# A change to a kernel

A Trainium2 kernel in Tile for eight cores. Each change is traced through the code before it is run; then its result is given, and at the end why.

## The inputs

From the reference program:

~~~python
D_MODEL = 1024
BATCH = 1
SEQ = 1024
DEPTH = 2
PLE_DIM = 256
GRID_W = 64
N_MIXERS = 2
N_A_LAYERS = (DEPTH + 1) // 2
N_B_LAYERS = DEPTH // 2
SG_CHUNK = 128
SG_INNER = 2 * D_MODEL
SG_GROUPS = 8
NA_HEAD_DIM = 64
NA_HEADS = D_MODEL // NA_HEAD_DIM
NA_WIN_ROWS = 8
NA_WIN_COLS = 16
NA_COL_BLOCK = 16
NA_KEY_COLS = NA_COL_BLOCK + NA_WIN_COLS
FFN_HIDDEN = ((8 * D_MODEL // 3 + 127) // 128) * 128
CONV_WIDTH = 3
DEEPNORM_ALPHA = (2 * DEPTH) ** 0.25
DEEPNORM_BETA = (8 * DEPTH) ** -0.25
LN_EPS = 1e-5
NEG_INF = -1e30
kernel_name = "hybrid_gmlp_natten_convffn_deepnorm_encoder"
_first_inputs = setup_float32
_narrow_inputs = setup_float32
~~~

The reference program's inputs, by name, type and shape, before any split over the cores:

~~~text
x: bfloat16 [1, 1024, 1024]
p: bfloat16 [2, 1, 1024, 256]
sg_w_in: bfloat16 [1, 1024, 4096]
sg_b_in: bfloat16 [1, 4096]
sg_ln_g: bfloat16 [1, 2048]
sg_ln_b: bfloat16 [1, 2048]
sg_w_s: bfloat16 [1, 8, 128, 128]
sg_b_s: bfloat16 [1, 8, 128]
sg_w_out: bfloat16 [1, 2048, 1024]
sg_b_out: bfloat16 [1, 1024]
na_w_qkv: bfloat16 [1, 1024, 3072]
na_b_qkv: bfloat16 [1, 3072]
na_rpb: bfloat16 [1, 16, 15, 31]
na_w_o: bfloat16 [1, 1024, 1024]
na_b_o: bfloat16 [1, 1024]
ln1_g: bfloat16 [2, 1024]
ln1_b: bfloat16 [2, 1024]
ln2_g: bfloat16 [2, 1024]
ln2_b: bfloat16 [2, 1024]
ffn_w_up: bfloat16 [2, 1024, 5632]
ffn_b_up: bfloat16 [2, 5632]
ffn_conv_w: bfloat16 [2, 3, 5632]
ffn_conv_b: bfloat16 [2, 5632]
ffn_w_down: bfloat16 [2, 2816, 1024]
ffn_b_down: bfloat16 [2, 1024]
ple_w_proj: bfloat16 [2, 256, 1024]
ple_w_gate: bfloat16 [2, 1024, 1024]
ple_b_gate: bfloat16 [2, 1024]
~~~

## The kernel

This version passes the check below. Parts that the changes do not touch are left out, as marked.

~~~python
import numpy as np
import concourse.bass as bass
import concourse.tile as tile
from concourse import mybir
from concourse.libnrt import (
    TRN2_NUM_CORES_PER_NODE,
    PhysicalAddress,
    get_dma_mask_from_physical,
    logical_to_physical_core_id,
)
BF = mybir.dt.bfloat16
F32 = mybir.dt.float32
A = mybir.ActivationFunctionType
OP = mybir.AluOpType
ET = mybir.EngineType
RG = [list(range(8))]
D = 1024
H = 1408
MT = 11
EPS = 1e-5
ALPHA = 4.0 ** 0.25
RING = 19
NODE = TRN2_NUM_CORES_PER_NODE
ALL = ("core_a", "core_b", "hbm")
def input_shard_spec():
    return {
        "x": (None, ("core_a", "core_b"), None),
        "p": (None, None, ALL, None),
        "sg_ln_g": (None, "hbm"),
        "sg_ln_b": (None, "hbm"),
        "sg_w_s": (None, "hbm", None, None),
        "sg_b_s": (None, "hbm", None),
        "sg_w_out": (None, "hbm", None),
        "na_rpb": (None, ALL, None, None),
        "ffn_w_down": (None, "hbm", None),
    }
class Target:
    def __init__(self, arm, rank):
        logical = arm.logical - arm.logical % 8 + rank
        phys = logical_to_physical_core_id(logical, arm.node_id_4 & 1, trn_type="TRN2")
        self.pa = PhysicalAddress.from_phys(phys)
        self.mask = get_dma_mask_from_physical(arm.pa.phys, phys)
def kernel(tc, ins, outs):
    nc = tc.nc
    V, S, G, PE, SP = nc.vector, nc.scalar, nc.gpsimd, nc.tensor, nc.sync
    pid = nc.partition_id()
    s = pid % 2
    def pool(**kw):
        p = tc.sbuf_pool(**kw)
        return p
    with tc.sbuf_pool(name="const", bufs=1) as cp, \
# ... lines 52 to 55 left out
        def bank(name, shape=(128, 512), dt=F32):
            return ps.tile(list(shape), dt, name=name, tag="bank")
        st_recv = cp.tile([128, 2, 2], F32, name="st_recv")
        xe = [cp.tile([128, 2, 8, 130], BF, name=f"xe{l}") for l in range(2)]
        halo = [cp.tile([128, 4, 8], BF, name=f"halo{l}") for l in range(2)]
        part_recv = [cp.tile([128, D], BF, name=f"prt{i}") for i in range(3)]
        qT = cp.tile([128, 8, 128], BF, name="qT")
        kT = cp.tile([128, 8, 128], BF, name="kT")
        vT = cp.tile([128, 8, 128], BF, name="vT")
        og = cp.tile([128, 8, 128], BF, name="og")
        yx = cp.tile([128, 2, 512], BF, name="yx")
# ... lines 67 to 85 left out
        def ph(i, n, off=0):
            if off == 0:
                ph.cur[i] = ap.tile([128, 2304], BF, name=f"ph{i}_{ph.cnt}", tag=f"ph{i}")
                ph.cnt += 1
            return ph.cur[i][:, off:off + n]
        ph.cur, ph.cnt = {}, 0
        loads = []
        def wload(tile_ap, src, depth=3):
            d = SP.dma_start(out=tile_ap, in_=src)
            if len(loads) >= depth:
                tc.add_manual_dep(
                    d.ins, loads[-depth].ins.name,
                    mybir.DependencyInfo(mybir.DependencyClass.Sync, mybir.DependencyReason.DATA),
                    reason="pace")
            loads.append(d)
            return d
        idf_np = np.eye(128, dtype=np.float32)
        id_t = nc.inline_tensor(idf_np, name="ident_tbl")
        idf = cp.tile([128, 128], F32, name="idf")
# ... lines 105 to 109 left out
        rows = {}
        rowt = cp.tile([128, D], BF, name="rowt")
        wz = cp.tile([128, 512], BF, name="wz")
        V.memset(wz[:], 0.0)
        V.memset(rowt[:], 0.0)
        bupt = cp.tile([128, 2, H], BF, name="bupt")
        V.memset(bupt[:], 0.0)
        eflag_t = cp.tile([128, 2, 4], BF, name="eflag")
        V.memset(eflag_t[:], 0.0)
        selr = cp.tile([128, 8, 128], BF, name="selr")
        def warm(n, after=None):
            scr = bank("warm")
            for _ in range(n):
                mm = PE.matmul(scr[:], wz[:, 0:128], wz[:], start=True, stop=True)
                if after is not None:
                    tc.add_manual_dep(
                        mm.ins, after.ins.name,
                        mybir.DependencyInfo(mybir.DependencyClass.Sync, mybir.DependencyReason.DATA),
                        reason="order")
        nhalf = cp.tile([128, 2], F32, name="nhalf")
        V.memset(nhalf[:], -0.5)
        dmy = cp.tile([128, 1], F32, name="dmy")
        S.activation(dmy[:], nhalf[:, 0:1], A.Gelu)
        ident = cp.tile([128, 128], BF, name="ident")
# ... lines 134 to 136 left out
        aident = cp.tile([128, 128], BF, name="aident")
        V.tensor_scalar(aident[:], idf[:], ALPHA, None, op0=OP.mult)
        def row(name, src, n, eng=S):
            i = len(rows)
            dst = rowt[i:i + 1, 0:n]
            if len(src.shape) == 3:
                dst = dst.rearrange("o (a b) -> o a b", a=src.shape[1])
            eng.dma_start(out=dst, in_=src)
            rows[name] = (rowt[:], selr[:, i, :])
        w_in = ins["sg_w_in"]
        Wv = []
        for i in range(4):
            t = wp.tile([128, 2, D], BF, name=f"wv{i}", tag="A", bufs=RING)
# ... lines 150 to 154 left out
        vecA = cp.tile([96, 128], BF, name="vecA")
        def vrows(t, r0, n, src, eng):
            eng.dma_start(out=t[r0:r0 + n, :], in_=src)
        vrows(vecA, 0, 8, ins["sg_b_in"][0, bass.ds(s * 1024, 1024)].rearrange("(m p) -> m p", p=128), G)
        ws_raw = ap.tile([128, 4, 128], BF, name="ws_raw")
# ... lines 160 to 166 left out
        VA = {}
# ... lines 168 to 193 left out
        sel = cp.tile([64, 8, 47], BF, name="sel")
        G.dma_start(out=sel[:].rearrange("p a b -> p (a b)"), in_=sel_t[:, :])
        msk = cp.tile([128, 32], F32, name="msk")
        G.dma_start(out=msk[:], in_=msk_t[:, :])
        rpa = cp.tile([30, 64], BF, name="rpa")
        G.memset(rpa[:], 0.0)
        rsrc = ins["na_rpb"][0].rearrange("h e d -> (h e) d")
        G.dma_start(out=rpa[:, 0:31], in_=rsrc)
        G.dma_start(out=rpa[:, 32:63], in_=rsrc)
        vecF = []
        for l in range(2):
            t = cp.tile([110, 128], BF, name=f"vecF{l}")
# ... lines 206 to 222 left out
        par = cp.tile([128, 2], F32, name="par")
        G.dma_start(out=par[:], in_=par_t[bass.ds(s, 1), :, :].rearrange("o p c -> (o p) c"))
# ... lines 225 to 233 left out
        with coll as cc:
            sem_i = [0]
            def next_sem():
                sem_i[0] += 1
                return cc.sems[sem_i[0] - 1]
            def send_partner(dst, src):
                sm = next_sem()
                for arm in tc.SwitchCoreId([ET.Pool], n=2 * NODE):
                    me = arm.logical % 8
                    t = Target(arm, me ^ 1)
                    cc.remote_dma(dst, src, remote_sem=sm, pid=t.pa.pnc, routing_id=t.pa.rid,
                                  dma_engine_mask=t.mask)
                cc.wait_inc(sm, 16, acquire=[dst])
            warm(7)
            xT = ap.tile([128, 8, 256], BF, name="xT")
# ... lines 249 to 261 left out
            pt_raw = ap.tile([128, 2, 256], BF, name="pt_raw")
# ... lines 263 to 276 left out
            st6 = tp.tile([128, 2, 2, 6], F32, name="st6")
            st = ap.tile([128, 2, 2], F32, name="st")
# ... lines 279 to 284 left out
            vA = cp.tile([128, 96], F32, name="vA")
# ... lines 286 to 288 left out
            wsT = ap.tile([128, 4, 128], BF, name="wsT")
            pw_ = bank("wsp", (128, 4, 128), BF)
            for g in range(4):
                PE.transpose(pw_[:, g, :], ws_raw[:, g, :], ident[:])
            V.tensor_copy(wsT[:], pw_[:])
            u = ph(2, 2048).rearrange("p (b m t) -> p b m t", b=2, m=8)
            for m in range(8):
                if m % 2 == 0:
                    Wu = wp.tile([128, 8, 256], BF, name=f"wu{m}", tag="A", bufs=RING)
                    for j in range(2):
                        wload(Wu[:, 4 * j:4 * j + 4, :],
                              w_in[0, j * 512:(j + 1) * 512, bass.ds(s * 1024 + m * 128, 256)]
                              .rearrange("(k p) c -> p k c", p=128))
                pu = bank(f"pu{m}", (128, 2, 128))
                for k in range(8):
                    PE.matmul(pu[:].rearrange("p b t -> p (b t)"), Wu[:, k, (m % 2) * 128:(m % 2 + 1) * 128], xT[:, k, :],
                              start=(k == 0), stop=(k == 7))
                S.activation(u[:, :, m, :], pu[:], A.Gelu, bias=vA[:, m:m + 1])
                if m % 4 == 3:
                    b = 1 - m // 4
                    V.tensor_tensor(vg[:, b, :], v[:, b, :], gB, op=OP.mult)
            Wo = []
            for i in range(4):
                t = wp.tile([128, 2, D], BF, name=f"wo{i}", tag="A", bufs=RING)
                for j in range(2):
                    k = 2 * i + j
                    wload(t[:, j, :], ins["sg_w_out"][0, k * 128:(k + 1) * 128, :])
                Wo.append(t)
            vF, Bc = [], []
            for l in range(2):
                t = cp.tile([128, 110], F32, name=f"vF{l}")
                pf = bank(f"vFp{l}", (128, 128), BF)
                PE.transpose(pf[:, 0:110], vecF[l][:], ident[0:110, 0:110])
                V.tensor_copy(t[:], pf[:, 0:110])
                c = cp.tile([128, 22], F32, name=f"Bc{l}")
                G.tensor_tensor(c[:], t[:, 0:22], t[:, 22:44], op=OP.add)
                G.tensor_tensor(c[:], c[:], t[:, 44:66], op=OP.add)
                G.tensor_tensor(c[:], c[:], t[:, 66:88], op=OP.mult)
                G.tensor_tensor(c[:], c[:], t[:, 88:110], op=OP.add)
                vF.append(t)
                Bc.append(c)
            pT = ap.tile([128, 2, 2, 128], BF, name="pT")
            ppt = bank("ppt", (128, 2, 2, 128), BF)
            for l in range(2):
                for k in range(2):
                    PE.transpose(ppt[:, l, k, :], pt_raw[:, l, k * 128:(k + 1) * 128], ident[:])
            V.tensor_copy(pT[:], ppt[:])
            mv = ap.tile([128, 2, 2], F32, name="mv")
            dm = ap.tile([128, 2], F32, name="dm")
            for b in range(2):
                V.tensor_tensor(mv[:, b, :], st[:, b, :], st_recv[:, 1 - b, :], op=OP.add)
                V.tensor_tensor(dm[:, b:b + 1], st[:, b, 0:1], st_recv[:, 1 - b, 0:1], op=OP.subtract)
            V.tensor_scalar(mv[:], mv[:], 0.5, None, op0=OP.mult)
            V.tensor_tensor(dm[:], dm[:], dm[:], op=OP.mult)
            V.tensor_scalar(dm[:], dm[:], 0.25, EPS, op0=OP.mult, op1=OP.add)
            V.tensor_tensor(dm[:], dm[:], mv[:, :, 1], op=OP.add)
            rs = ap.tile([128, 2, 2], F32, name="rs")
            G.tensor_tensor(rs[:, :, 0], dm[:], nhalf[:], op=OP.pow)
            V.scalar_tensor_tensor(rs[:, :, 1], mv[:, :, 0], -1.0, rs[:, :, 0], op0=OP.mult, op1=OP.mult)
            wr = ph(6, 2048).rearrange("p (b w g t) -> p b w g t", b=2, w=2, g=4)
            for b in (1, 0):
                V.tensor_scalar(wr[:, b, 0], wsT[:], rs[:, b, 0:1], None, op0=OP.mult)
                V.tensor_scalar(wr[:, b, 1], wsT[:], rs[:, b, 1:2], None, op0=OP.mult)
            y = ph(4, 2048).rearrange("p (b m t) -> p b m t", b=2, m=8)
            pm = {}
            for b in (1, 0):
                for q in range(2):
                    pm[b, q] = bank(f"pm{b}{q}", (128, 4, 128))
                    PE.matmul(pm[b, q][:].rearrange("p a t -> p (a t)"), rows["bs"][1],
                              rows["bs"][0][:, q * 512:(q + 1) * 512], start=True, stop=False)
                    for i in range(4):
                        m = 4 * q + i
                        g = m // 2
                        PE.matmul(pm[b, q][:, i, :], bB[:, m * 128:(m + 1) * 128], wsT[:, g, :],
                                  start=False, stop=False)
            for b in (1, 0):
                for q in range(2):
                    for i in range(4):
                        m = 4 * q + i
                        g = m // 2
                        PE.matmul(pm[b, q][:, i, :], vg[:, b, m * 128:(m + 1) * 128], wr[:, b, 0, g, :],
                                  start=False, stop=False)
                        PE.matmul(pm[b, q][:, i, :], gB[:, m * 128:(m + 1) * 128], wr[:, b, 1, g, :],
                                  start=False, stop=(i == 3))
                    V.tensor_tensor(y[:, b, 4 * q:4 * q + 4, :], pm[b, q][:], u[:, b, 4 * q:4 * q + 4, :], op=OP.mult)
            S.activation(dmy[:], u[:, 0, 7, 0:1], A.Gelu_apprx_tanh)
            def partner_part(lhs_of_k, rhs_of_k, nk, idx):
                out = ap.tile([128, D], BF, name=f"ppo{idx}", tag="ppo")
                for h in range(2):
                    pp = bank(f"pp{idx}{h}")
                    for k in range(nk):
                        PE.matmul(pp[:], lhs_of_k(k, 1), rhs_of_k(k, h), start=(k == 0), stop=(k == nk - 1))
                    if h == 0:
                        S.copy(out[:, 0:512], pp[:])
                    else:
                        V.tensor_copy(out[:, 512:1024], pp[:])
                send_partner(part_recv[idx][:], out[:])
            last_mm = [None]
            def own_part(lhs_of_k, rhs_of_k, nk, brow, resT, recv, name):
                po = [bank(f"po{name}{h}") for h in range(2)]
                last = None
                for h in range(2):
                    PE.matmul(po[h][:], brow[1], brow[0][:, h * 512:(h + 1) * 512], start=True, stop=False)
                for k in range(8):
                    PE.matmul(po[k // 4][:, (k % 4) * 128:(k % 4 + 1) * 128], resT(k), aident[:],
                              start=False, stop=False)
                for h in range(2):
                    for c0, w in (((0, 512),) if h == 0 else ((0, 256), (256, 256))):
                        fin = c0 + w == 512
                        for k in range(nk):
                            last = PE.matmul(po[h][:, c0:c0 + w], lhs_of_k(k, 0), rhs_of_k(k, h)[:, c0:c0 + w], start=False,
                                             stop=(fin and recv is None and k == nk - 1))
                        if recv is not None:
                            last = PE.matmul(po[h][:, c0:c0 + w], ident[:], recv[:, h * 512 + c0:h * 512 + c0 + w],
                                             start=False, stop=fin)
                last_mm[0] = last
                return po
            def layer_norm_T(po, gcol, bcol, dst, name, nwarm=7):
                warm(nwarm, last_mm[0])
                s6 = tp.tile([128, 4, 6], F32, name="s6")
                m2 = tp.tile([128, 2], F32, name="m2")
                for i in range(4):
                    V.bn_stats(s6[:, i, :], po[i // 2][:, (i % 2) * 256:(i % 2 + 1) * 256])
                V.bn_aggr(m2[:], s6[:])
                rr = tp.tile([128, 2], F32, name="rr")
                V.tensor_scalar(rr[:, 1:2], m2[:, 1:2], EPS, None, op0=OP.add)
                G.tensor_tensor(rr[:, 0:1], rr[:, 1:2], nhalf[:, 0:1], op=OP.pow)
                nmr = tp.tile([128, 1], F32, name="nmr")
                G.tensor_scalar(nmr[:], m2[:, 0:1], rr[:, 0:1], -1.0, op0=OP.mult, op1=OP.mult)
                xh = [tp.tile([128, 256], BF, name=f"xh{i}") for i in range(4)]
                for i in (0, 2, 1, 3):
                    src = po[i // 2][:, (i % 2) * 256:(i % 2 + 1) * 256]
                    if i < 2:
                        V.tensor_scalar(xh[i][:], src, m2[:, 0:1], rr[:, 0:1], op0=OP.subtract, op1=OP.mult)
                    else:
                        S.activation(xh[i][:], src, A.Identity, bias=nmr[:], scale=rr[:, 0:1])
                for i in (0, 2, 1, 3):
                    pt = bank(f"lnT{name}{i}", (128, 2, 128), BF)
                    for j in range(2):
                        PE.transpose(pt[:, j, :], xh[i][:, j * 128:(j + 1) * 128], ident[:])
                    for j in range(2):
                        k = 2 * i + j
                        if i != 2:
                            V.tensor_scalar(dst(k), pt[:, j, :], vA[:, gcol + k:gcol + k + 1],
                                            vA[:, bcol + k:bcol + k + 1], op0=OP.mult, op1=OP.add)
                        else:
                            S.activation(dst(k), pt[:, j, :], A.Identity, bias=vA[:, bcol + k:bcol + k + 1],
                                         scale=vA[:, gcol + k:gcol + k + 1])
            prp = bank("prp", (64, 30), BF)
            PE.transpose(prp[:], rpa[:], ident[0:30, 0:30])
            sa = sel[:]
            selx = []
            for i in range(2):
                sx = ph(i, 2048)[0:64].rearrange("p (k a b) -> p k a b", a=8, b=16)
                V.tensor_copy(sx, bass.AP(tensor=sa.tensor, offset=sa.offset + 16 * i,
                                          ap=[list(sa.ap[0]), [1, 16], [47, 8], [1, 16]]))
                selx.append(sx)
            rhs = ap.tile([64, 2, 2, 14], BF, name="rhs")
            G.memset(rhs[:, 1], -1.0e30)
            prv = prp[:].rearrange("p (h e) -> p h e", h=2)
            V.tensor_copy(rhs[0:32, 0], prv[0:32, :, 1:15])
            V.tensor_copy(rhs[32:64, 0], prv[32:64, :, 0:14])
            V.tensor_copy(rhs[0:32, 1, :, 2:10], prv[0:32, :, 3:11])
            V.tensor_copy(rhs[32:64, 1, :, 3:11], prv[32:64, :, 3:11])
            KORD = (0, 1, 4, 5, 2, 3, 6, 7)
            lhs_y = lambda k, b: y[:, b, k, :]
            rhs_o = lambda k, h: Wo[k // 2][:, k % 2, h * 512:(h + 1) * 512]
            partner_part(lhs_y, rhs_o, 8, 0)
            Tb = ap.tile([128, 1792], BF, name="Tb")[:].rearrange("p (t h i k) -> p t h i k", t=2, h=2, i=14)
            Tbv = Tb.rearrange("p t h i k -> p (t h i) k")
            for q in range(4):
                pT_ = bank(f"pTb{q}", (128, 8, 56))
                for j in range(8):
                    kc = q * 8 + j
                    PE.matmul(pT_[:, j, :], selx[(31 - kc) // 16][:, (31 - kc) % 16].rearrange("p a b -> p (a b)"), rhs[:].rearrange("p t h i -> p (t h i)"),
                              start=True, stop=True)
                mq = msk[:, q * 8:(q + 1) * 8]
                V.tensor_tensor(Tbv[:, :, q * 8:(q + 1) * 8], pT_[:].rearrange("p k x -> p x k"),
                                bass.AP(tensor=mq.tensor, offset=mq.offset, ap=[list(mq.ap[0]), [0, 56], list(mq.ap[1])]),
                                op=OP.add)
            po = own_part(lhs_y, rhs_o, 8, rows["bout"], lambda k: xT[:, k, 0:128], part_recv[0], "sg")
            def up_load(l, ci):
                pair = []
                w = 256 if ci < 5 else 128
                if ci == 5:
                    t5 = wp.tile([128, 8, 256], BF, name=f"up{l}5", tag="A", bufs=RING)
                for h in range(2):
                    if ci < 5:
                        t = wp.tile([128, 8, 256], BF, name=f"up{l}{h}{ci}", tag="A", bufs=RING)[:]
                    else:
                        t = t5[:, :, h * 128:(h + 1) * 128]
                    for j in range(2):
                        wload(t[:, 4 * j:4 * j + 4, :],
                              ins["ffn_w_up"][l, j * 512:(j + 1) * 512, bass.ds(s * H + h * 2816 + ci * 256, w)]
                              .rearrange("(k p) c -> p k c", p=128))
                    pair.append(t)
                return pair
            def dn_load(l):
                dn = []
                for i in range(6):
                    t = wp.tile([128, 2, D], BF, name=f"dn{l}{i}", tag="A", bufs=RING)
                    for j in range(2):
                        k = 2 * i + j
                        if k < MT:
                            wload(t[:, j, :], ins["ffn_w_down"][l, k * 128:(k + 1) * 128, :])
                            dn.append(t[:, j, :])
                return dn
            hT_last = [None]
            def ffn(l, po, part_idx, hook=None):
                X = xe[l]
                layer_norm_T(po, VA["l1g"] + 8 * l, VA["l1b"] + 8 * l, lambda k: X[:, 0, k, 1:129], f"f{l}")
                ed = tp.tile([128, 2, 8], BF, name="ed")
                V.tensor_copy(ed[:, 0, :], X[:, 0, :, 1])
                V.tensor_copy(ed[:, 1, :], X[:, 0, :, 128])
                sm, sh = next_sem(), next_sem()
                for arm in tc.SwitchCoreId([ET.Pool], n=2 * NODE):
# ... lines 505 to 508 left out
                    if me % 2 == 0:
                        tg = [(me - 1, 1, 0), (me - 2, 3, 0)]
                    else:
                        tg = [(me + 1, 0, 1), (me + 2, 2, 1)]
                    for dst, slot, e in tg:
# ... lines 514 to 518 left out
                    if me % 2 == 0:
                        n = (me >= 2) + (me <= 4)
                    else:
                        n = (me <= 5) + (me >= 3)
                    cc.wait_inc(sh, 8 * n, acquire=[halo[l][:]])
                cc.wait_inc(sm, 16, acquire=[X[:, 1, :, :]])
                V.scalar_tensor_tensor(X[:, 0, :, 0], X[:, 1, :, 128], podd, halo[l][:, 0, :], op0=OP.mult, op1=OP.add)
                V.scalar_tensor_tensor(X[:, 0, :, 129], X[:, 1, :, 1], peven, halo[l][:, 1, :], op0=OP.mult, op1=OP.add)
                V.scalar_tensor_tensor(X[:, 1, :, 0], X[:, 0, :, 128], peven, halo[l][:, 2, :], op0=OP.mult, op1=OP.add)
                V.scalar_tensor_tensor(X[:, 1, :, 129], X[:, 0, :, 1], podd, halo[l][:, 3, :], op0=OP.mult, op1=OP.add)
                hT = ap.tile([128, MT, 2, 128], BF, name=f"hT{l}", tag="hT")
                vf = vF[l]
                def taps(m, zz):
                    cs = []
                    for h in range(2):
                        z = zz[h]
                        col = h * 11 + m
                        t1 = tp.tile([128, 2, 128], F32, name="t1", bufs=4)
                        S.activation(t1[:], z[:, :, 1:129], A.Identity, bias=Bc[l][:, col:col + 1],
                                     scale=vf[:, 22 + col:23 + col])
                        V.scalar_tensor_tensor(t1[:], z[:, :, 0:128], vf[:, col:col + 1], t1[:], op0=OP.mult, op1=OP.add)
                        c = tp.tile([128, 2, 128], BF, name="c", bufs=4)
                        V.scalar_tensor_tensor(c[:], z[:, :, 2:130], vf[:, 44 + col:45 + col], t1[:], op0=OP.mult, op1=OP.add)
                        cs.append(c)
                    ga = tp.tile([128, 2, 128], BF, name="ga", bufs=3)
                    S.activation(ga[:], cs[0][:], A.Gelu_apprx_tanh)
                    G.tensor_tensor(hT[:, m, :, :], ga[:], cs[1][:], op=OP.mult)
                def edge(z, m, h):
                    PE.matmul(z[:, :, 0:130:129], bupt[:, h, m * 128:(m + 1) * 128],
                              eflag_t[:, l, :].rearrange("p (a b) -> p a b", a=2), start=False, stop=True)
                UG = 3
                ups = [up_load(l, 0), up_load(l, 1)]
                zg = {(m, h): bank(f"z{l}{m}{h}", (128, 2, 130)) for m in range(UG) for h in range(2)}
                W = lambda m, h, k: ups[m // 2][h][:, k, (m % 2) * 128:(m % 2 + 1) * 128]
                for k in KORD:
                    for (m, h), z in zg.items():
                        PE.matmul(z[:, 0, 1:129], W(m, h, k), X[:, 0, k, 1:129], start=(k == 0), stop=False)
                for m in range(UG):
                    for h in range(2):
                        z = zg[m, h]
                        for k in range(8):
                            PE.matmul(z[:, 1, 1:129], W(m, h, k), X[:, 1, k, 1:129], start=False, stop=False)
                        for k in range(8):
                            PE.matmul(z[:, :, 0:130:129], W(m, h, k), X[:, :, k, 0:130:129], start=False, stop=False)
                        edge(z, m, h)
                    taps(m, [zg[m, 0], zg[m, 1]])
                for m in range(UG, MT):
                    if m % 2 == 0:
                        ups.append(up_load(l, m // 2))
                    zz = []
                    for h in range(2):
                        z = bank(f"z{l}{m}{h}", (128, 2, 130))
                        for k in range(8):
                            PE.matmul(z[:], W(m, h, k), X[:, :, k, :], start=(k == 0), stop=False)
                        edge(z, m, h)
                        zz.append(z)
                    taps(m, zz)
                hT_last[0] = hT
                dn = dn_load(l)
                lk = lambda k, b: hT[:, k, b, :]
                rk = lambda k, h: dn[k][:, h * 512:(h + 1) * 512]
                partner_part(lk, rk, MT, part_idx)
                if hook is not None:
                    hook()
                return own_part(lk, rk, MT, rows[f"bd{l}"], lambda k: X[:, 0, k, 1:129], part_recv[part_idx], f"d{l}")
            po = ffn(0, po, 1)
            Wg0 = []
            for i in range(4):
                t = wp.tile([128, 2, D], BF, name=f"wg{i}", tag="A", bufs=RING)
                for j in range(2):
                    k = 2 * i + j
                    wload(t[:, j, :], ins["ple_w_gate"][0, k * 128:(k + 1) * 128, :])
                Wg0.append(t)
            Wp0 = wp.tile([128, 2, D], BF, name="wp0", tag="A", bufs=RING)
            wload(Wp0[:], ins["ple_w_proj"][0].rearrange("(k p) c -> p k c", p=128))
            hp = ap.tile([128, 8, 128], BF, name="hp0")
            for q in range(2):
                pj = bank(f"pj{q}", (128, 4, 128))
                for i in range(4):
                    m = q * 4 + i
                    for k in range(2):
                        PE.matmul(pj[:, i, :], Wp0[:, k, m * 128:(m + 1) * 128], pT[:, 0, k, :],
                                  start=(k == 0), stop=(k == 1))
                S.activation(hp[:, q * 4:(q + 1) * 4, :], pj[:], A.Copy, scale=0.5)
            S.activation(dmy[:], hT_last[0][:, MT - 1, 0, 0:1], A.Exp)
            x2T = ap.tile([128, 8, 128], BF, name="x2T")
            layer_norm_T(po, VA["l2g"], VA["l2b"], lambda k: x2T[:, k, :], "g0", 3)
            x3T = ap.tile([128, 8, 128], BF, name="x3T")
            wg = lambda k, m: Wg0[k // 2][:, k % 2, m * 128:(m + 1) * 128]
            pgs = [bank(f"pg{q}", (128, w, 128)) for q, w in enumerate((4, 2, 2))]
            for k in KORD:
                for i in range(4):
                    PE.matmul(pgs[0][:, i, :], wg(k, i), x2T[:, k, :], start=(k == 0 and i == 0), stop=False)
            for q, (m0, w) in enumerate(((0, 4), (4, 2), (6, 2))):
                for i in range(w):
                    for k in range(8):
                        if q > 0:
                            PE.matmul(pgs[q][:, i, :], wg(k, m0 + i), x2T[:, k, :], start=(k == 0 and i == 0), stop=False)
                    PE.matmul(pgs[q][:, i, :], rows["bg0"][0][:, (m0 + i) * 128:(m0 + i + 1) * 128],
                              rows["bg0"][1], start=False, stop=(i == w - 1))
                th = tp.tile([128, 4, 128], BF, name="th")
                S.activation(th[:, 0:w], pgs[q][:], A.Tanh, scale=0.5)
                tg_ = tp.tile([128, 4, 128], BF, name="tg_")
                V.scalar_tensor_tensor(tg_[:, 0:w], th[:, 0:w], 1.0, hp[:, m0:m0 + w, :], op0=OP.add, op1=OP.mult)
                V.tensor_tensor(x3T[:, m0:m0 + w, :], tg_[:, 0:w], x2T[:, m0:m0 + w, :], op=OP.add)
            def wqkv(i):
                t = wp.tile([128, 8, 256], BF, name=f"wqkv{i}", tag="A", bufs=RING)
                for j in range(2):
                    wload(t[:, 4 * j:4 * j + 4, :],
                          ins["na_w_qkv"][0, j * 512:(j + 1) * 512, i * 256:(i + 1) * 256].rearrange("(k p) c -> p k c", p=128))
                return t
            def a2a(dst, src):
                sm = next_sem()
                inc = cc.remote_dma_broadcast_einops(dst, src, remote_sem=sm, rearrange="R P S F -> S P R F")
                cc.wait_inc(sm, inc, acquire=[dst])
            def proj(w, m, t):
                pq = bank(f"pq{w}{m}", (128, 128))
                if m % 2 == 0:
                    proj.W = wqkv(w * 4 + m // 2)
                W = proj.W
                for k in range(8):
                    PE.matmul(pq[:], W[:, k, (m % 2) * 128:(m % 2 + 1) * 128], x3T[:, k, :],
                              start=(k == 0), stop=(k == 7))
                col = VA["qkb"] + w * 8 + m
                if w == 0:
                    V.tensor_scalar(t[:, m, :].rearrange("p (b r q) -> p r b q", r=2, b=4),
                                    pq[:].rearrange("p (r b q) -> p r b q", r=2, b=4), vA[:, col:col + 1], 0.125,
                                    op0=OP.add, op1=OP.mult)
                elif m % 2 == 0:
                    V.tensor_scalar(t[:, m, :], pq[:], vA[:, col:col + 1], None, op0=OP.add)
                else:
                    S.activation(t[:, m, :], pq[:], A.Identity, bias=vA[:, col:col + 1])
            qkv = [ph((3, 3, 4)[w], 1024, (0, 1024, 0)[w]).rearrange("p (a b) -> p a b", a=8) for w in range(3)]
# ... lines 652 to 660 left out
            for c in range(8):
                u0 = (0, 0, 0, 0, 4, 4, 8, 8)[c]
                n = (8, 8, 9, 11, 9, 11, 8, 8)[c]
                geo.append((u0, n, u0 - 2 * c + 7, 1 if 2 <= c <= 5 else 0))
            Vb = ph(6, 2048).rearrange("p (a b d) -> p a b d", a=4, b=4)
            vw = ph(5, 2048).rearrange("p (a b r k) -> p a b r k", a=4, b=4, r=4)
            def v_gather():
                for b0, k0, st_ in ((0, 0, 32), (1, 8, 16)):
                    va = vTr[:, :, k0:k0 + 32]
                    V.tensor_copy(vw[:, :, b0:(4 if b0 == 0 else 3):(3 if b0 == 0 else 1)].rearrange("p a b r k -> p a r b k"),
                                  bass.AP(tensor=va.tensor, offset=va.offset,
                                          ap=[list(va.ap[0]), [256, 4], [64, 4], [st_, 2], [1, 32]]))
            def v_windows():
                for q in range(2):
                    pV = bank(f"pV{q}", (128, 2, 4, 128), BF)
                    for a in range(2):
                        for b in range(4):
                            PE.transpose(pV[:, a, b, :], vw[:, 2 * q + a, b].rearrange("p r k -> p (r k)"), ident[:])
                    if q == 0:
                        V.tensor_copy(Vb[:, 0:2], pV[:])
                    else:
                        S.copy(Vb[:, 2:4], pV[:])
            Pts = [ph(1, 1536), ph(2, 1536)]
            Ps, sums, rcs, dgs, PTs, pSs = {}, {}, {}, {}, {}, {}
            def att_s(c):
                u0, n, d, kind = geo[c]
                nk = n * 32
                for h in range(2):
                    pSs[c, h] = bank(f"pS{c}{h}")
                for b in range(4):
                    for h in range(2):
                        hs = slice(h * 64, (h + 1) * 64)
                        PE.matmul(pSs[c, h][b * 32:(b + 1) * 32, 0:nk], qT[hs, c, b * 32:(b + 1) * 32],
                                  kTr[hs, u0:u0 + n, K0[b]:K0[b] + 32], start=True, stop=True)
                sums[c] = tp.tile([128, 2], F32, name="sm_", bufs=4)
            lgs = {}
            def att_d(c, h):
                u0, n, d, kind = geo[c]
                nk = n * 32
                lg = tp.tile([128, 352], F32, name="lg", bufs=3)
                nm = tp.tile([128, 1], F32, name="nm", bufs=6)
                V.tensor_tensor_reduce(lg[:, 0:nk], pSs[c, h][:, 0:nk],
                                       Tb[:, kind, h, d - 1:d - 1 + n, :].rearrange("p a b -> p (a b)"),
                                       op0=OP.add, op1=OP.min, scale=-1.0, scalar=3.0e38, accum_out=nm[:])
                lgs[c, h] = lg, nm
            def att_x(c, h):
                u0, n, d, kind = geo[c]
                nk = n * 32
                lg, nm = lgs[c, h]
                if n > 8:
                    P = Pt[c, h]
                else:
                    P = tp.tile([128, 256], BF, name="P", bufs=6)
                S.activation(P[:, 0:nk], lg[:, 0:nk], A.Exp, bias=nm[:], scale=-1.0, accum_out=sums[c][:, h:h + 1])
                Ps[c, h] = P
            def att_r(c):
                rc = tp.tile([128, 2], F32, name="rc", bufs=4)
                V.reciprocal(rc[:], sums[c][:])
                for h in range(2):
                    dg = tp.tile([128, 128], BF, name="dg", bufs=4)
                    G.tensor_scalar(dg[:], ident[:], rc[:, h:h + 1], None, op0=OP.mult)
                    dgs[c, h] = dg
            def att_t(c, h):
                ni = 3 if geo[c][1] > 8 else 2
                pP = bank(f"pP{c}{h}", (128, 3, 128))
                for i in range(ni):
                    PE.matmul(pP[:, i, :], Ps[c, h][:, i * 128:(i + 1) * 128], dgs[c, h][:], start=True, stop=True)
                PTs[c, h] = (pP[:, 0:ni, :], tp.tile([128, 3, 128], BF, name="PT", bufs=8))
            def att_v(c):
                u0, n, d, kind = geo[c]
                ni = 3 if n > 8 else 2
                pO = bank(f"pO{c}", (128, 128))
                for b in range(4):
                    for h in range(2):
                        hs = slice(h * 64, (h + 1) * 64)
                        bs_ = slice(b * 32, (b + 1) * 32)
                        for i in range(ni):
                            PE.matmul(pO[hs, bs_], Vb[:, u0 // 4 + i, b, hs], PTs[c, h][1][:, i, bs_],
                                      start=(i == 0), stop=(i == ni - 1))
                V.tensor_copy(oT[:, c, :].rearrange("p (r b q) -> p b r q", r=2, b=4),
                       pO[:].rearrange("p (b r q) -> p b r q", r=2, b=4))
# ... lines 742 to 746 left out
            with tc.manual_schedule(engines={ET.PE, ET.DVE, ET.Activation}):
# ... lines 748 to 763 left out
                att_x(1, 1)
                warm(1)
                for c in range(8):
                    ni = 3 if geo[c][1] > 8 else 2
                    att_t(c, 0)
                    att_t(c, 1)
# ... lines 770 to 773 left out
                    if c < 6:
                        att_x(c + 2, 0)
                        att_x(c + 2, 1)
                    if c < 7:
                        att_r(c + 1)
                    V.tensor_copy(PTs[c, 1][1][:, 0:ni], PTs[c, 1][0])
                    if c == 2:
                        v_gather()
                    if c == 3:
                        v_windows()
                    if c < 5:
                        att_s(c + 3)
                    for i in ((), (), (), (0, 1), (2,), (3,), (4, 5), (6,))[c]:
                        att_v(i)
                    warm(1 if 2 < c < 5 else 2)
                att_v(7)
            S.activation(dmy[:], oT[:, 7, 0:1], A.Gelu_apprx_tanh)
            a2a(og[:], oT)
            warm(6)
            Wat = []
            for i in range(4):
                t = wp.tile([128, 2, D], BF, name=f"wat{i}", tag="A", bufs=RING)
                for j in range(2):
                    k = 2 * i + j
                    wload(t[:, j, :], ins["na_w_o"][0, k * 128:(k + 1) * 128, :])
                Wat.append(t)
            po = own_part(lambda k, b: og[:, k, :], lambda k, h: Wat[k // 2][:, k % 2, h * 512:(h + 1) * 512], 8,
                          rows["bo"], lambda k: x3T[:, k, :], None, "at")
            po = ffn(1, po, 2)
            Wg1 = []
            for i in range(4):
                t = wp.tile([128, 2, D], BF, name=f"wgb{i}", tag="A", bufs=RING)
                for j in range(2):
                    k = 2 * i + j
                    wload(t[:, j, :], ins["ple_w_gate"][1, k * 128:(k + 1) * 128, :])
                Wg1.append(t)
            Wp1 = wp.tile([128, 2, D], BF, name="wp1", tag="A", bufs=RING)
            wload(Wp1[:], ins["ple_w_proj"][1].rearrange("(k p) c -> p k c", p=128))
            hq = ph(0, 1024)
            for h in range(2):
                pj = bank(f"pk{h}")
                for k in range(2):
                    PE.matmul(pj[:], pT[:, 1, k, :], Wp1[:, k, h * 512:(h + 1) * 512], start=(k == 0), stop=(k == 1))
                S.activation(hq[:, h * 512:(h + 1) * 512], pj[:], A.Copy, scale=0.5)
            x2b = ph(0, 1024, 1024).rearrange("p (a b) -> p a b", a=8)
            bg1 = lambda c0, w: rows["bg1"][0][:, c0:c0 + w]
            pg0 = bank("pgf0", (128, 256))
            PE.matmul(pg0[:, 0:128], rows["bg1"][1], bg1(0, 128), start=True, stop=False)
            layer_norm_T(po, VA["l2g"] + 8, VA["l2b"] + 8, lambda k: x2b[:, k, :], "g1", 3)
            sent = (next_sem(), next_sem())
            arrive = [(next_sem(), next_sem()) for _ in range(4)]
            pieces = ((0, 128), (128, 128), (256, 256), (512, 256), (768, 256))
            for c0, w in pieces:
                e, o = c0 // 256, c0 % 256
                def transposed():
                    px = bank(f"px{c0}", (128, 2, 128))
                    for i in range(w // 128):
                        PE.matmul(px[:, i, :], x2b[:, c0 // 128 + i, :], ident[:], start=True, stop=True)
                    return px[:].rearrange("p a b -> p (a b)")[:, 0:w]
                if c0 == 0:
                    px = transposed()
                    pg = pg0
                else:
                    pg = bank(f"pgf{c0}", (128, 256))
                    PE.matmul(pg[:, 0:w], rows["bg1"][1], bg1(c0, w), start=True, stop=False)
                for n, k in enumerate(KORD):
                    PE.matmul(pg[:, 0:w], x2b[:, k, :], Wg1[k // 2][:, k % 2, c0:c0 + w],
                              start=False, stop=(n == 7))
                if c0 > 0:
                    px = transposed()
                th = tp.tile([128, 256], BF, name="thf")
                S.activation(th[:, 0:w], pg[:, 0:w], A.Tanh, scale=0.5)
                tg_ = tp.tile([128, 256], BF, name="tgf")
                V.scalar_tensor_tensor(tg_[:, 0:w], th[:, 0:w], 1.0, hq[:, c0:c0 + w], op0=OP.add, op1=OP.mult)
                yo = ypc[e * 2][:, 0, o:o + w]
                V.tensor_tensor(yo, px, tg_[:, 0:w], op=OP.add)
                near, far = arrive[e]
                for arm in tc.SwitchCoreId([ET.Pool], n=2 * NODE):
                    me = arm.logical % 8
                    if me != 0:
                        t = Target(arm, 0)
                        cc.remote_dma(ypc[e * 2 + me // 4][:, me % 4, o:o + w], yo, remote_sem=far if me > 3 else near,
                                      local_sem=sent[me // 4], pid=t.pa.pnc, routing_id=t.pa.rid,
                                      dma_engine_mask=t.mask)
                        cc.wait_inc(sent[me // 4], t.mask.bit_count(), acquire_for_writing=[yo], block_collective=(c0 == 768))
                    else:
                        bits = [Target(arm, r).mask.bit_count() for r in range(8)]
                        cc.wait_inc(near, sum(bits[1:4]), acquire=[ypc[e * 2][:, 1:4, o:o + w]])
                        cc.wait_inc(far, sum(bits[4:]), acquire=[ypc[e * 2 + 1][:, :, o:o + w]])
            with tc.If(pid == 0, preferred_fallthrough_block=True):
                for e, r0, r1 in ((0, 0, 1), (1, 0, 1), (0, 1, 4), (0, 4, 8), (1, 1, 4), (1, 4, 8), (2, 0, 4), (3, 0, 4),
                                  (2, 4, 8), (3, 4, 8)):
# ... lines 866 to 869 left out
~~~

## The check

Each version is built for the chip and then run in the instruction-level simulator with its race detector on. The run must end, and the outputs must be finite and agree with the reference within bounds. A version can fail by a data race, a semaphore race, a deadlock, NaN or inf, wrong values, a read of memory that it has not written, or a refusal by the build. The simulator fills memory that was never written with NaN and refuses most reads of bytes that still belong to an earlier tile. Tile gives a tile its slot at its first write; tiles of one tag take their slots in the order in which the code first writes them, while other ready work may be reordered; a deadlock over slots is found when the kernel is built.

## Change 1, to the kernel above

~~~diff
--- before.py
+++ after.py
@@ -377,47 +377,47 @@
                 for h in range(2):
                     pp = bank(f"pp{idx}{h}")
                     for k in range(nk):
-                        PE.matmul(pp[:], lhs_of_k(k, 1), rhs_of_k(k, h), start=(k == 0), stop=(k == nk - 1))
+                        PE.matmul(pp[:], lhs_of_k(k, 1), rhs_of_k(k, h * 512, 512), start=(k == 0), stop=(k == nk - 1))
                     if h == 0:
                         S.copy(out[:, 0:512], pp[:])
                     else:
                         V.tensor_copy(out[:, 512:1024], pp[:])
                 send_partner(part_recv[idx][:], out[:])
             last_mm = [None]
-            def own_part(lhs_of_k, rhs_of_k, nk, brow, resT, recv, name):
-                po = [bank(f"po{name}{h}") for h in range(2)]
+            SPAN = ((0, 512), (512, 256), (768, 256))
+            def own_start(brow, resT, name):
+                po = [bank(f"po{name}{i}", (128, w)) for i, (c0, w) in enumerate(SPAN)]
+                for (c0, w), t in zip(SPAN, po):
+                    PE.matmul(t[:], brow[1], brow[0][:, c0:c0 + w], start=True, stop=False)
+                for k in range(8):
+                    i = 0 if k < 4 else k // 2 - 1
+                    o = k * 128 - SPAN[i][0]
+                    PE.matmul(po[i][:, o:o + 128], resT(k), aident[:], start=False, stop=False)
+                return po
+            def own_part(lhs_of_k, rhs_of_k, nk, po, recv):
                 last = None
-                for h in range(2):
-                    PE.matmul(po[h][:], brow[1], brow[0][:, h * 512:(h + 1) * 512], start=True, stop=False)
-                for k in range(8):
-                    PE.matmul(po[k // 4][:, (k % 4) * 128:(k % 4 + 1) * 128], resT(k), aident[:],
-                              start=False, stop=False)
-                for h in range(2):
-                    for c0, w in (((0, 512),) if h == 0 else ((0, 256), (256, 256))):
-                        fin = c0 + w == 512
-                        for k in range(nk):
-                            last = PE.matmul(po[h][:, c0:c0 + w], lhs_of_k(k, 0), rhs_of_k(k, h)[:, c0:c0 + w], start=False,
-                                             stop=(fin and recv is None and k == nk - 1))
-                        if recv is not None:
-                            last = PE.matmul(po[h][:, c0:c0 + w], ident[:], recv[:, h * 512 + c0:h * 512 + c0 + w],
-                                             start=False, stop=fin)
+                for (c0, w), t in zip(SPAN, po):
+                    for k in range(nk):
+                        last = PE.matmul(t[:], lhs_of_k(k, 0), rhs_of_k(k, c0, w), start=False,
+                                         stop=(recv is None and k == nk - 1))
+                    if recv is not None:
+                        last = PE.matmul(t[:], ident[:], recv[:, c0:c0 + w], start=False, stop=True)
                 last_mm[0] = last
-                return po
+                return [po[0][:, 0:256], po[0][:, 256:512], po[1][:], po[2][:]]
             def layer_norm_T(po, gcol, bcol, dst, name, nwarm=7):
                 warm(nwarm, last_mm[0])
                 s6 = tp.tile([128, 4, 6], F32, name="s6")
                 m2 = tp.tile([128, 2], F32, name="m2")
                 for i in range(4):
-                    V.bn_stats(s6[:, i, :], po[i // 2][:, (i % 2) * 256:(i % 2 + 1) * 256])
+                    V.bn_stats(s6[:, i, :], po[i])
                 V.bn_aggr(m2[:], s6[:])
                 rr = tp.tile([128, 2], F32, name="rr")
-                V.tensor_scalar(rr[:, 1:2], m2[:, 1:2], EPS, None, op0=OP.add)
-                G.tensor_tensor(rr[:, 0:1], rr[:, 1:2], nhalf[:, 0:1], op=OP.pow)
+                G.tensor_scalar(rr[:, 0:1], m2[:, 1:2], EPS, -0.5, op0=OP.add, op1=OP.pow)
                 nmr = tp.tile([128, 1], F32, name="nmr")
                 G.tensor_scalar(nmr[:], m2[:, 0:1], rr[:, 0:1], -1.0, op0=OP.mult, op1=OP.mult)
                 xh = [tp.tile([128, 256], BF, name=f"xh{i}") for i in range(4)]
                 for i in (0, 2, 1, 3):
-                    src = po[i // 2][:, (i % 2) * 256:(i % 2 + 1) * 256]
+                    src = po[i]
                     if i < 2:
                         V.tensor_scalar(xh[i][:], src, m2[:, 0:1], rr[:, 0:1], op0=OP.subtract, op1=OP.mult)
                     else:
@@ -452,7 +452,7 @@
             V.tensor_copy(rhs[32:64, 1, :, 3:11], prv[32:64, :, 3:11])
             KORD = (0, 1, 4, 5, 2, 3, 6, 7)
             lhs_y = lambda k, b: y[:, b, k, :]
-            rhs_o = lambda k, h: Wo[k // 2][:, k % 2, h * 512:(h + 1) * 512]
+            rhs_o = lambda k, c0, w: Wo[k // 2][:, k % 2, c0:c0 + w]
             partner_part(lhs_y, rhs_o, 8, 0)
             Tb = ap.tile([128, 1792], BF, name="Tb")[:].rearrange("p (t h i k) -> p t h i k", t=2, h=2, i=14)
             Tbv = Tb.rearrange("p t h i k -> p (t h i) k")
@@ -466,7 +466,7 @@
                 V.tensor_tensor(Tbv[:, :, q * 8:(q + 1) * 8], pT_[:].rearrange("p k x -> p x k"),
                                 bass.AP(tensor=mq.tensor, offset=mq.offset, ap=[list(mq.ap[0]), [0, 56], list(mq.ap[1])]),
                                 op=OP.add)
-            po = own_part(lhs_y, rhs_o, 8, rows["bout"], lambda k: xT[:, k, 0:128], part_recv[0], "sg")
+            po = own_part(lhs_y, rhs_o, 8, own_start(rows["bout"], lambda k: xT[:, k, 0:128], "sg"), part_recv[0])
             def up_load(l, ci):
                 pair = []
                 w = 256 if ci < 5 else 128
@@ -576,11 +576,11 @@
                 hT_last[0] = hT
                 dn = dn_load(l)
                 lk = lambda k, b: hT[:, k, b, :]
-                rk = lambda k, h: dn[k][:, h * 512:(h + 1) * 512]
+                rk = lambda k, c0, w: dn[k][:, c0:c0 + w]
                 partner_part(lk, rk, MT, part_idx)
                 if hook is not None:
                     hook()
-                return own_part(lk, rk, MT, rows[f"bd{l}"], lambda k: X[:, 0, k, 1:129], part_recv[part_idx], f"d{l}")
+                return own_part(lk, rk, MT, own_start(rows[f"bd{l}"], lambda k: X[:, 0, k, 1:129], f"d{l}"), part_recv[part_idx])
             po = ffn(0, po, 1)
             Wg0 = []
             for i in range(4):
@@ -789,7 +789,8 @@
                 att_v(7)
             S.activation(dmy[:], oT[:, 7, 0:1], A.Gelu_apprx_tanh)
             a2a(og[:], oT)
-            warm(6)
+            po = own_start(rows["bo"], lambda k: x3T[:, k, :], "at")
+            warm(3)
             Wat = []
             for i in range(4):
                 t = wp.tile([128, 2, D], BF, name=f"wat{i}", tag="A", bufs=RING)
@@ -797,8 +798,7 @@
                     k = 2 * i + j
                     wload(t[:, j, :], ins["na_w_o"][0, k * 128:(k + 1) * 128, :])
                 Wat.append(t)
-            po = own_part(lambda k, b: og[:, k, :], lambda k, h: Wat[k // 2][:, k % 2, h * 512:(h + 1) * 512], 8,
-                          rows["bo"], lambda k: x3T[:, k, :], None, "at")
+            po = own_part(lambda k, b: og[:, k, :], lambda k, c0, w: Wat[k // 2][:, k % 2, c0:c0 + w], 8, po, None)
             po = ffn(1, po, 2)
             Wg1 = []
             for i in range(4):
~~~

### Trace

1. The hunks, in order.
   - `partner_part`: the right-hand callback now takes `(k, c0, w)`, called with `h * 512, 512`.
   - `own_part` splits into `own_start` (bias and residual matmuls) and the rest. There are three PSUM tiles of tag `bank` with widths 512, 256, 256, where there were two of 512. It returns four 256-column APs.
   - `layer_norm_T`: `po[i]` replaces the slices of two tiles, and one GpSimd `tensor_scalar` replaces a VectorE add plus a GpSimd `pow`.
   - `rhs_o`, `rk` and the `Wat` lambda take the new signature.
   - The calls for `sg` and `d{l}` nest `own_start`; for `at`, `own_start` moves up to just after `a2a`, and `warm(6)` becomes `warm(3)`.

2. Does every caller match the new callback? `partner_part` is called with `rhs_o` and with `rk`. Both return `...[:, c0:c0 + w]`, so h=0 yields columns 0..511 and h=1 yields 512..1023, as before. `own_part` receives `rhs_o`, `rk` and the `Wat` lambda, called with (0,512), (512,256), (768,256). In `rk`, `dn[k]` is `t[:, j, :]`, a `[128, 1024]` AP, and `dn[k][:, 768:1024]` is in bounds. All three callbacks agree.

3. Do the residual columns land correctly? `i = 0 if k < 4 else k // 2 - 1`, and `o = k * 128 - SPAN[i][0]`.
   - k=0: tile 0, offset 0. k=3: tile 0, offset 384.
   - k=4: i=1, offset 512-512=0. k=5: i=1, offset 128.
   - k=6: i=2, offset 768-768=0. k=7: i=2, offset 128, ending at 256.
   
   Every column of each tile is covered once. The bias writes `brow[0][:, c0:c0 + w]` at full width.

4. Are the accumulation flags sound? Each tile starts with a full-width `start=True` matmul, then residual and weight matmuls with `start=False`. The Trainium skill's PSUM page says the first matmul clears written-bits over the whole 2 KiB bank on the quadrants it writes, so two groups open at once there, each with its own `start=True`, would harm each other. A 256-column fp32 tile is 1 KiB, but PSUM tiles are padded to one bank, so tiles 1 and 2 occupy different banks. The only `start=True` in each bank comes first, and no later one clears it. With `recv`, `stop=True` falls on the identity matmul over `recv[:, c0:c0 + w]`; without it, on k = nk-1. Each group closes once, at its last matmul. Sums are unchanged.

5. Are the returned pieces in the right order? `[po[0][:, 0:256], po[0][:, 256:512], po[1][:], po[2][:]]` are global columns 0, 256, 512, 768. `V.bn_stats(s6[:, i, :], po[i])` reads 256 columns into each of four records. `xh[i]` reads `po[i]`, and `k = 2 * i + j` keeps its meaning. All three users (`f0`/`f1`, `g0`, `g1`) receive the list from `own_part`, and `ffn` returns that list. No call still indexes a tile pair.

6. Could the third bank deadlock the tag? PSUM has 8 banks; the `ps` pool line is left out, and eight is the ceiling for simultaneous holders.
   - `ffn` start: three `po`, one `warm`, four `lnT` make eight. The six `zg` tiles come next and reuse slots; `po` is finished by the four `xh` instructions, which depend on no later bank. `lnT` slots end with the affine copies. In code order `xh` precedes every transpose, so neither VectorE nor ScalarE blocks on a later bank before freeing `po`.
   - `zg`: six are open together while k runs over `KORD`, all later than `po`; six fit by themselves.
   - Final layer: three `po`, `pk0`, `pk1`, `pg0`, one `warm`. `pk` tiles end in the `S.activation` into `hq`, independent of `po`. `pg0` stays held to the tail; with `po`, `warm` and one `lnT` the unavoidable holders are six.
   - `sg`: `prp`, two `pp` and four `pTb` are each drained to SBUF without needing `po`.
   
   Even a seven-bank pool leaves a free bank at each of these points; no cycle appears.

7. Does the early `own_start` at `at` read live data? It reads `rows["bo"]`, `x3T`, `aident`; `x3T` was written by the gate loop and read by `proj`, and it is an `ap` tile of its own name. `og` is read only later in `own_part`, still after `cc.wait_inc(sm, inc, acquire=[dst])`. The three open banks sit beside one `warm` bank. The preceding neighbours on TensorE are `att_v(7)` and its `pO` bank, freed by a VectorE copy that does not depend on `po`. The following `warm(3)` writes a different bank. The first use of `po` outside TensorE is `bn_stats`, ordered by Tile after the last weight matmul. The early open group is not disturbed.

8. Is the new GpSimd instruction legal and equal? `G.tensor_scalar(rr[:, 0:1], m2[:, 1:2], EPS, -0.5, op0=OP.add, op1=OP.pow)` has SBUF input and output, so the PSUM ban on GpSimd does not apply. It gives (var + EPS)^-0.5 with immediate scalars; the adjacent `nmr` instruction already mixes a pointer and an immediate in `G.tensor_scalar`, and `pow` already runs on GpSimd in `tensor_tensor`. `tensor_scalar` with `pow` on this engine is a new combination, and the Trainium skill does not list it either way. Both component facilities are printed as working. The value is positive, since variance is nonnegative plus 1e-5.

9. What went with the removed VectorE add? It wrote `rr[:, 1:2]`, now never written. Does anything read it? Readers of `rr` are `rr[:, 0:1]` in `nmr`, in the VectorE normalisation and in the ScalarE scale; none touches column 1. The ordering from `bn_aggr` to GpSimd is now carried directly by `m2`. The `nmr` read follows a GpSimd write of the same partitions; the GPSIMD page's stale-read warning concerns partitions of a different core, and each core here reads its own sixteen. Column 1 is harmlessly blank.

10. Do names or dependencies break? New names are `posg0..2`, `pod00..02`, `poat0..2`, `pod10..12`, distinct. `last_mm[0]` is still set from the final matmul, here always tile 2's, before `layer_norm_T` uses it in `warm`. The exchange still sends before the matmul that consumes `recv`: `partner_part` precedes `own_start` in code for both `sg` and `ffn`. No semaphore count changes.

11. Weighing: no deterministic fault was found in indices, flags or lifetimes. The riskiest new access is the pair of 256-wide PSUM tiles, closed by padding to a bank and a full-width `start=True` in each. The remaining uncertainty is the builder's acceptance of `pow` in a GpSimd `tensor_scalar`. The forecast is a pass.

Verdict before the run: it passes the check (chance of passing: 88 in 100).

### Result

The version was refused by the build.

~~~text
AssertionError: tensor_scalar on nc.gpsimd: op0=add and op1=pow must each be one of bypass, add, subtract, mult, max, min, is_equal, is_gt, is_ge, is_le, is_lt, the Pool engine's TENSOR_SCALAR op set (neuron-cc: NCC_IXCG966 "Instruction engine check failed (Pool)"; a bit-vector op pair is a Vector-engine-only form there, NCC_IBIR766). not_equal and the bit-vector ops run on nc.vector.tensor_scalar; divide, pow, mod and abs_max on neither engine's tensor_scalar
~~~

## Trying a fix

Steps 8 and 11 left open whether the builder accepts `pow` in a GpSimd `tensor_scalar`; that is the refused pair, op0=add and op1=pow, in the `rr[:, 0:1]` line. The repair keeps the add in an allowed `G.tensor_scalar` and `pow` in `G.tensor_tensor` against `nhalf`, both on GpSimd, without the VectorE hop.

~~~diff
--- before.py
+++ after.py
@@ -413,5 +413,6 @@
                 V.bn_aggr(m2[:], s6[:])
                 rr = tp.tile([128, 2], F32, name="rr")
-                G.tensor_scalar(rr[:, 0:1], m2[:, 1:2], EPS, -0.5, op0=OP.add, op1=OP.pow)
+                G.tensor_scalar(rr[:, 1:2], m2[:, 1:2], EPS, None, op0=OP.add)
+                G.tensor_tensor(rr[:, 0:1], rr[:, 1:2], nhalf[:, 0:1], op=OP.pow)
                 nmr = tp.tile([128, 1], F32, name="nmr")
                 G.tensor_scalar(nmr[:], m2[:, 0:1], rr[:, 0:1], -1.0, op0=OP.mult, op1=OP.mult)
~~~

The add is in the allowed set, and `pow` in `G.tensor_tensor` with `nhalf` passed in the starting version. Tile orders the two through `rr[:, 1:2]`, and the value is unchanged. The remaining risk is a fault that the early refusal hid: three `po` banks held from the early `own_start`, or a slot deadlock over tag `bank`. The walk through the banks showed none, so a pass is likely. Chance of passing: 85 in 100.

The patched version passed the check.

The run confirms that the add and the power as two GpSimd instructions build and that the result stays within bounds; the patched version was not run on a chip. The patch cures the fault. It gives up the fusion into one instruction but keeps the work off VectorE and leaves the three-bank split and the early `own_start` intact. No other printed `tensor_scalar` uses `pow`.

## Why change 1 failed

The rule that decides the case comes from the build's message: an op must belong to the set of the instruction form on its engine, and it is not enough that the engine runs the op in another form. For a GpSimd `tensor_scalar` that set holds `add` but not `pow`, and the message allows `pow` in VectorE's `tensor_scalar` no more than in GpSimd's. Before the change these lines kept to it, with the add in a `tensor_scalar` and the power in a `tensor_tensor` whose exponent came from the tile `nhalf`, set to -0.5.

On a chip. The build refuses this version, so no program exists and nothing reaches a chip.

The trace in hindsight. Step 8 went wrong. It noticed that "`tensor_scalar` with `pow` on this engine is a new combination", then let it through because "Both component facilities are printed as working". It assumed that an ALU operation accepted in one instruction is accepted in another. The printed code gave a warning, though not the rule: the passing kernel passes a tile of exponents to `G.tensor_tensor(..., op=OP.pow)`, both here and for `rs`. Its printed `G.tensor_scalar` calls use only `OP.mult`, and its printed `V.tensor_scalar` calls only add, subtract and mult.

Step 11 named the builder's acceptance of this `pow` as the remaining doubt and still forecast a pass at 88, too high for a doubt left open.

Step 6 closes by saying that even a seven-bank pool leaves a free bank at each point. That does not follow from its own count of eight at the `ffn` start; seven banks would suffice there only if one were freed and reused. The patched version passed with the three-bank split unchanged.

To carry over. When a change gives a `tensor_scalar` a new op, as by fusing two instructions into one, check each op against the set that this instruction accepts on that engine. `pow` in a GpSimd `tensor_tensor` does not license `pow` in `tensor_scalar`.
